# A change to a kernel

A Trainium2 kernel in Tile. Each change is traced through the code before it is run; then its result is given, and at the end why.

## The inputs

From the reference program:

~~~python
D_MODEL = 1024
BATCH = 1
SEQ = 1024
DEPTH = 2
N_MIXERS = 2
NORM_EPS = 1e-5
DILATED_GROUPS = ((128, 1), (512, 4), (2048, 16))
N_GROUPS = len(DILATED_GROUPS)
ATTN_HEADS = 8
HEAD_DIM = D_MODEL // ATTN_HEADS
ATTN_WIDTH = ATTN_HEADS * HEAD_DIM
ATTN_IN = N_GROUPS * 3 * ATTN_WIDTH
ATTN_BLOCK = 128
ROPE_THETA = 10000.0
GLA_HEADS = 4
GLA_KEY_DIM = D_MODEL // 2
GLA_VAL_DIM = D_MODEL
GLA_DK = GLA_KEY_DIM // GLA_HEADS
GLA_DV = GLA_VAL_DIM // GLA_HEADS
GLA_GATE_RANK = 16
GLA_GATE_NORMALIZER = 16.0
GLA_CHUNK = 64
GLA_IN = 2 * GLA_KEY_DIM + 2 * GLA_VAL_DIM + GLA_GATE_RANK
D_FF = 4 * D_MODEL
kernel_name = "hybrid_dilated_attn_gla_sqrelu"
_drawn_inputs = setup_inputs
def setup_inputs(seed: int = 0) -> dict:
    key = jax.random.key(seed)
    ks = jax.random.split(key, 16)
    n_attn = (DEPTH + 1) // N_MIXERS
    n_gla = DEPTH // N_MIXERS
    def w(k, shape, fan_in):
        return jax.random.normal(k, shape, jnp.float32) * (fan_in ** -0.5)
    def gain(k, shape):
        return 1.0 + 0.02 * jax.random.normal(k, shape, jnp.float32)
    return {
        "x": jax.random.normal(ks[0], (BATCH, SEQ, D_MODEL), jnp.float32),
        "norm_mix_w": gain(ks[1], (DEPTH, D_MODEL)),
        "norm_mlp_w": gain(ks[2], (DEPTH, D_MODEL)),
        "final_norm_w": gain(ks[3], (D_MODEL,)),
        "attn_w_in": w(ks[4], (n_attn, D_MODEL, ATTN_IN), D_MODEL),
        "attn_w_out": w(ks[5], (n_attn, ATTN_WIDTH, D_MODEL), ATTN_WIDTH),
        "gla_w_in": w(ks[6], (n_gla, D_MODEL, GLA_IN), D_MODEL),
        "gla_w_gate_up": w(ks[7], (n_gla, GLA_GATE_RANK, GLA_KEY_DIM), GLA_GATE_RANK),
        "gla_b_gate": 0.02 * jax.random.normal(ks[8], (n_gla, GLA_KEY_DIM), jnp.float32),
        "gla_norm_w": gain(ks[9], (n_gla, GLA_DV)),
        "gla_w_out": w(ks[10], (n_gla, GLA_VAL_DIM, D_MODEL), GLA_VAL_DIM),
        "mlp_w_up": w(ks[11], (DEPTH, D_MODEL, D_FF), D_MODEL),
        "mlp_w_down": w(ks[12], (DEPTH, D_FF, D_MODEL), D_FF),
    }
def setup_inputs(seed=0):
    import zlib
    import numpy as np
    out = dict(_drawn_inputs(seed))
    spreads = {}
    factors = {'norm_mix_w': 2.924,
     'final_norm_w': 9.054,
     'gla_b_gate': 8.0,
     'gla_norm_w': 20.291,
     'norm_mlp_w': 2.728}
    for name, (base, spread) in spreads.items():
        noise = np.random.default_rng([zlib.crc32(name.encode()), seed]).standard_normal(out[name].shape)
        drawn = base * np.exp(spread * noise) if base else spread * noise
        out[name] = __import__('jax').numpy.asarray(drawn.astype(out[name].dtype))
    for name, factor in factors.items():
        out[name] = (out[name] * factor).astype(out[name].dtype)
    return out
~~~

## The kernel

This version passes the check below. Parts that the changes do not touch are left out, as marked.

~~~python
import math
from collections import deque
from contextlib import ExitStack
import concourse.bass as bass
import concourse.tile as tile
from concourse import mybir
from concourse._compat import with_exitstack
F32 = mybir.dt.float32
F32R = mybir.dt.float32r
BF16 = mybir.dt.bfloat16
U32 = mybir.dt.uint32
AF = mybir.ActivationFunctionType
# ... lines 13 to 16 left out
P = 128
# ... lines 18 to 21 left out
HEADS = 8
HD = 128
AW = HEADS * HD
NG = 3
# ... lines 26 to 36 left out
def hybrid_trunk(ctx, tc, x, norm_mix, norm_mlp, norm_fin, a_in, a_out, g_in, g_up, g_b, g_nw,
                 g_out, m_up, m_down, tab, msk, gmask, ident_d, out):
    nc = tc.nc
    pe, act, dve, pool, sp = nc.tensor, nc.scalar, nc.vector, nc.gpsimd, nc.sync
    cst = ctx.enter_context(tc.tile_pool(name="cst", bufs=1))
    wk = ctx.enter_context(tc.tile_pool(name="wk", bufs=1))
# ... lines 43 to 46 left out
        return wk.tile(shape, dt, name=name, tag="h8", bufs=12)
    def k4(shape, dt, name):
        return wk.tile(shape, dt, name=name, tag="k4", bufs=25)
    def t2(shape, dt, name):
        return wk.tile(shape, dt, name=name, tag="t2", bufs=8)
    def r6(shape, name):
        return wk.tile(shape, F32, name=name, tag="r6", bufs=1)
    def sm(shape, name):
        return wk.tile(shape, F32, name=name, tag="sm", bufs=19)
# ... lines 56 to 70 left out
    def tick():
        now[0] += 1
        run_due()
        for _ in range(rate[0]):
# ... lines 75 to 88 left out
    class Weights:
# ... lines 90 to 109 left out
        def prep(self, eng=pool):
# ... lines 111 to 126 left out
            act.activation(hi, src, AF.Copy)
# ... lines 128 to 154 left out
    def load_norm_w(row):
        t = k4([P, D], F32, "wbc")
        sp.dma_start(t, bass.AP(tensor=row.tensor, offset=row.offset, ap=[[0, P], [1, D]]))
# ... lines 158 to 162 left out
    def split(hi, lo, src, on_act=True):
        if on_act:
            act.activation(hi, src, AF.Copy)
# ... lines 166 to 170 left out
    def rstd_of(ss, n, scale):
        v, y, t = (sm([P, n], name) for name in "vyt")
        act.activation(t, ss, AF.Ln, scale=scale, bias=eps)
        dve.tensor_scalar(v, ss, scale, EPS, op0=OP.mult, op1=OP.add)
        act.activation(y, t, AF.Exp, scale=-0.5)
# ... lines 176 to 183 left out
    def row_rstd(rows):
        n = len(rows)
        ss = sm([P, n], "ss")
        for i, r in enumerate(rows):
            junk = t2([P, D], BF16, "junk")
            act.activation(junk, r, AF.Square, accum_out=ss[:, i:i + 1])
        return rstd_of(ss, n, 1.0 / D)
    def norm_scale(rows, wbc, step=512, y=None):
        y = row_rstd(rows) if y is None else y
        xn = [k4([P, D], F32, "xn") for _ in rows]
# ... lines 194 to 207 left out
    def turn_eight(srcs):
        ps = [bank("pT") for _ in range(2)]
# ... lines 210 to 218 left out
        def at(tiles, k):
            n = 4 // len(tiles)
            return tiles[k // n][:, k % n, :]
# ... lines 222 to 228 left out
    class Halves:
        def __init__(self, xs, wbc, up, spill):
# ... lines 231 to 234 left out
            self.two = lambda name, dt: [k4([P, 2, 512], dt, name) for _ in range(2)]
# ... lines 236 to 242 left out
        def turn(self, p, pairs=(0, 2, 1, 3)):
            if p % 2 == 0 and (p // 2, 0) not in self.a:
                for k in range(2):
                    self.a[p // 2, k] = self.one("a", F32)
            xn = self.xn[p]
            if self.wbc is not None:
                for c in range(2):
                    dst = self.a[p // 2, c][0][:, :, 256 * (p % 2):256 * (p % 2) + 256]
                    dst = dst.rearrange("p k (i e t) -> p k i e t", e=2, t=64)
                    cols = [512 * c + 128 * k for k in range(4)]
                    for e, ps in enumerate(turn_eight([xn[i][:, n:n + 128] for n in cols for i in range(2)])):
                        act.activation(dst[:, :, :, e, :], ps.rearrange("p (k i t) -> p k i t", k=4, i=2), AF.Copy)
                return
            for kp in pairs:
                ps = bank("pT").rearrange("p (k t) -> p k t", k=2)
                for k in range(2):
                    for i in range(2):
                        c = 256 * kp + 128 * k
                        pe.transpose(ps[:, k, 128 * i:128 * i + 128], xn[i][:, c:c + 128], ident)
                dst = self.a[p // 2, kp // 2][0][:, 2 * (kp % 2):2 * (kp % 2) + 2, 256 * (p % 2):256 * (p % 2) + 256]
                for k in range(2):
                    act.activation(dst[:, k, :], ps[:, k, :], AF.Copy, scale=self.wcol[:, 2 * kp + k:2 * kp + k + 1])
# ... lines 265 to 276 left out
        def first_high(self, c, kp):
            ps, s = self.ps[c, kp], self.up.h[("a11", "a12")[c]]
            for k in range(2):
                n = 2 * kp + k
                act.activation(s.hi[0][:, n, :256], ps[:, k, :], AF.Copy, scale=self.wcol[:, 4 * c + n:4 * c + n + 1])
# ... lines 282 to 287 left out
        def first_keep(self, c, kp):
            ps, a = self.ps.pop((c, kp)), self.a[0, c]
            for k in range(2):
                n = 2 * kp + k
                act.activation(a[0][:, n, :256], ps[:, k, :], AF.Copy, scale=self.wcol[:, 4 * c + n:4 * c + n + 1])
        def split(self, name, src, c, hi, lo):
# ... lines 294 to 297 left out
            for x, t in pieces(c, src, s.hi):
                act.activation(t, x, AF.Copy)
            for x, t, r in pieces(c, src, s.hi, s.lo):
                dve.tensor_tensor(r, x, t.bitcast(F32), op=OP.subtract)
        def combine(self, c, to, x, y, op):
            for t, u, v in pieces(c, to, x, y):
                dve.tensor_tensor(t, u, v, op=op)
        def cut(self, name, c):
            a = self.a
            src = {"a11": a.get((0, 0)), "a12": a.get((0, 1)), "a22": a.get((1, 1)),
                   "s1": getattr(self, "s1", None), "s2": getattr(self, "s2", None),
                   "s3": a.get((1, 0)), "s4": a.get((0, 1))}[name]
# ... lines 310 to 324 left out
        def middle(self, tb):
            if tb == 3:
                self.turn(0)
# ... lines 328 to 330 left out
            elif tb == 5:
                self.turn(1)
# ... lines 333 to 335 left out
            elif tb == 7:
                self.turn(2)
# ... lines 338 to 351 left out
        def finish(self):
# ... lines 353 to 363 left out
            self.turn(3)
# ... lines 365 to 421 left out
        def finish_keys(self, low_rank):
# ... lines 423 to 432 left out
            self.turn(2)
# ... lines 434 to 442 left out
            self.turn(3)
# ... lines 444 to 507 left out
    class Ahead:
        def __init__(self, take, raw, out):
# ... lines 510 to 512 left out
            for p in range(AHEAD):
                self.plan(p)
        def plan(self, p):
# ... lines 516 to 530 left out
            def cut(hi, lo, src, *stored):
                act.activation(hi, src, AF.Copy)
# ... lines 533 to 561 left out
        def step(self):
            late = list(self.behind)
            self.behind.clear()
            for fn in late:
# ... lines 566 to 568 left out
    class Trickle:
        def __init__(self, out):
# ... lines 571 to 573 left out
            for p in range(GH):
                self.plan(p)
# ... lines 576 to 581 left out
        def rows(self, k):
            if k < 0:
                return
            raw, scale = self.raw.pop(k), gnw[:, k % 2:k % 2 + 1]
            both = [k4([P, D], F32R, n) for n in ("whi", "wlo")]
            act.activation(both[0], raw, AF.Copy, scale=scale)
            def rest():
                dve.scalar_tensor_tensor(both[1], raw, scale, both[0].bitcast(F32), op0=OP.mult, op1=OP.subtract)
                for t, to in zip(both, wout[k]):
                    sp.dma_start(to, t.bitcast(F32))
            self.behind.append(rest)
        def plan(self, p):
            r = {}
            def load():
                t = wk.tile([P, 3, 4, DK], F32, name="traw", tag="r6", bufs=1)
                x = t2([P, 4, DK], F32, "traw1")
                r.update(b11=t[:, 0], b12=t[:, 1], b22=t[:, 2], b21=x)
                for n, (k, b) in (("b11", (0, 0)), ("b21", (1, 0)), ("b22", (1, 1)), ("b12", (0, 1))):
                    sp.dma_start(r[n], cols(g_in, 512 * b + DK * p, DK, 4 * k, 4))
            def cut(src, hi, lo, i, j):
                both = k4([P, 2, 4, DK], F32R, "tb")
                h, l = both[:, 0], both[:, 1]
                act.activation(h, r[src], AF.Copy)
                def rest():
                    dve.tensor_tensor(l, r[src], h.bitcast(F32), op=OP.subtract)
                    for t, n, k in ((h, hi, i), (l, lo, j)):
                        sp.dma_start(self.out[p][PARTS.index(n)][:, 512 * k:512 * k + 512]
                                     .rearrange("p (a b) -> p a b", a=4), t.bitcast(F32))
                self.behind.append(rest)
            def less(a, b, c):
                dve.tensor_tensor(r[a], r[b], r[c], op=OP.subtract)
            def d():
                cut("b22", "d", "d", 0, 1)
                less("b11", "b12", "b11")
            def three():
                cut("b11", "bh", "bl", 1, 1)
                less("b12", "b22", "b12")
                less("b22", "b22", "b11")
            def four():
                cut("b22", "bh", "bl", 0, 0)
                less("b21", "b21", "b22")
            self.todo.extend((lambda: (load(), self.rows(2 * p - 2)), lambda: self.rows(2 * p - 1),
                              lambda: cut("b11", "ah", "al", 0, 0),
                              lambda: cut("b21", "ah", "al", 1, 1),
                              d, three,
                              lambda: (four(), self.load_rows(2 * p)),
                              lambda: cut("b12", "gh", "gl", 0, 0),
                              lambda: (cut("b21", "gh", "gl", 1, 1), self.load_rows(2 * p + 1))))
# ... lines 630 to 634 left out
    def raw_k4():
        return [k4([P, 4, 256], F32, "praw") for _ in range(2)]
# ... lines 637 to 639 left out
    class Up:
# ... lines 641 to 649 left out
        def load(self, p):
            if p < NP:
                self.raw[p] = [k4([P, 4, 256], F32, "raw") for _ in range(2)]
# ... lines 653 to 664 left out
        def cut(self, hi, lo, src):
            act.activation(hi, src, AF.Copy)
# ... lines 667 to 726 left out
        def copy(self, p, name):
            e = t2([P, 512], F32, name)
            act.activation(e, self.st[p]["X"], AF.Copy)
# ... lines 730 to 752 left out
        def add(self, p, s):
            st = self.st[p]
            if s == 1:
                c = st["c11"] = t2([P, 512], F32, "c11")
# ... lines 757 to 759 left out
            else:
                c = st["c12"] = t2([P, 512], F32, "c12")
# ... lines 762 to 827 left out
    og = [drp.tile([S, NG, HD + 2], F32, name=f"og{h}") for h in range(HEADS)]
# ... lines 829 to 832 left out
    vscr = drp.tile([S, NG, AW], F32, name="vscr")
    rscr = drp.tile([S], F32, name="rscr")
    qks = [[drp.tile([P, 2, 512], F32, name=f"qks{h}_{i}") for i in range(2)] for h in range(GH)]
    gks = [drp.tile([P, 4, S], F32, name=f"gks{h}") for h in range(GH)]
    zscr, gscr, uscr = (drp.tile([S, D], F32, name=n) for n in ("zscr", "gscr", "uscr"))
    wpre = [[[drp.tile([P, 1024], F32, name=f"wp{i}_{p}_{n}") for n in PARTS] for p in range(AHEAD)] for i in range(3)]
    wout = [tuple(drp.tile([P, D], F32, name=f"wo{k}_{n}") for n in range(2)) for k in range(KT)]
    gnw = masks[:, 132:134]
    class Values:
# ... lines 842 to 886 left out
        def rounded(self, n):
# ... lines 888 to 891 left out
            act.activation(hi, t, AF.Copy)
# ... lines 893 to 898 left out
        def product(self, n, blocks=range(4), apart=False):
# ... lines 900 to 902 left out
            if fresh and m == 0 and blocks[0] == 0:
                self.acc[s] = [bank("p" + s) for _ in range(4)]
# ... lines 905 to 914 left out
        def copy(self, name, s, t):
# ... lines 916 to 919 left out
            else:
                c = t2([P, 512], F32, name)
            act.activation(c, self.acc[s][t], AF.Copy)
            self.c[name, t] = c
        def add(self, name, s, t, g):
# ... lines 925 to 927 left out
            row = 512 * half + 128 * t
            sp.dma_start(self.put(g)[row:row + 128, 512 * quad:512 * quad + 512], c)
# ... lines 930 to 967 left out
    class RawValues(Values):
# ... lines 969 to 973 left out
        def copy(self, name, s, t):
# ... lines 975 to 978 left out
            else:
                c = t2([P, 512], F32, name)
            act.activation(c, self.acc[s][t], AF.Copy, scale=self.root(name, t))
# ... lines 982 to 986 left out
    def at(t, fn, rank=5):
        agenda.setdefault(t, []).append((rank, fn))
    def advance():
        clock[0] += 1
        for _, fn in sorted(agenda.pop(clock[0], []), key=lambda e: e[0]):
# ... lines 992 to 998 left out
    def load_values(g, h):
        v = k4([P, NB, HD], F32, "v")
        c = slice(HD * h, HD * h + HD)
        if g == 0:
            sp.dma_start(v, vscr.rearrange("(b p) g c -> p b g c", p=P)[:, :, 0, c])
        elif g == 1:
            for b in range(2):
                sp.dma_start(v.rearrange("p (r b) c -> p r b c", b=2)[:, :, b, :],
                             vscr[512 * b:512 * b + 512].rearrange("(p r) g c -> p r g c", r=4)[:, :, 1, c])
        else:
            src = vscr.rearrange("(m j q e) g c -> q m j e g c", j=4, q=2, e=2)
            for q in range(2):
                sp.dma_start(v[64 * q:64 * q + 64].rearrange("p (j e) c -> p j e c", e=2), src[q][:, :, :, 2, c])
        return v
    scale = HD ** -0.5
    class Attention:
        def __init__(self, g, h, qT, kT):
            self.g, self.h, self.qT, self.kT, self.st = g, h, qT, kT, {}
        def scores(self, j):
            ps = bank("pS").rearrange("p (i k) -> p i k", i=2)
            for i in range(2):
                b = 2 * j + i
                k0, n, m0 = keys_of(self.g, b)
                pe.matmul(ps[:, i, :128 * n], self.qT[:, 128 * b:128 * b + 128], self.kT[:, k0:k0 + 128 * n],
                          start=True, stop=True)
            self.st[j] = ps
        def soft(self, j):
            ps = self.st[j]
            tile_ = k4([P, 2, 512], F32, "pt")
            pt = tile_[:, 0, :].rearrange("p (i k) -> p i k", i=2)
            if j % 2 == 0:
                self.row = t2([P, 4, HD + 2], F32, "orow")
            for i in range(2):
                k0, n, m0 = keys_of(self.g, 2 * j + i)
                r = 2 * (j % 2) + i
                m = self.row[:, r, HD + 1:HD + 2]
                dve.tensor_tensor_reduce(pt[:, i, :128 * n], ps[:, i, :128 * n], masks[:, m0:m0 + 128 * n],
                                         -scale, 1e38, op0=OP.add, op1=OP.min, accum_out=m)
                act.activation(pt[:, i, :128 * n], pt[:, i, :128 * n], AF.Exp, scale=-1.0,
                               bias=m, accum_out=self.row[:, r, HD:HD + 1])
            self.st[j] = tile_, self.row
        def turn(self, j):
            tile_, row = self.st[j]
            pt = tile_[:, 0, :].rearrange("p (i k) -> p i k", i=2)
            ps = bank("pP")
            n = 0
            for i in range(2):
                for s in range(keys_of(self.g, 2 * j + i)[1]):
                    pe.transpose(ps[:, 128 * n:128 * n + 128], pt[:, i, 128 * s:128 * s + 128], ident)
                    n += 1
            act.activation(tile_[:, 1, :128 * n], ps[:, :128 * n], AF.Copy)
        def values(self, j):
            tile_, row = self.st.pop(j)
            g, h = self.g, self.h
            if j % 2 == 0:
                self.po = bank("pO").rearrange("p (b d) -> p b d", d=HD)
            po = self.po
            n = 0
            for i in range(2):
                k0, nk, _ = keys_of(g, 2 * j + i)
                for s in range(nk):
                    pe.matmul(po[:, 2 * (j % 2) + i, :], tile_[:, 1, 128 * n:128 * n + 128], self.v[:, k0 // 128 + s, :],
                              start=(s == 0), stop=(s == nk - 1))
                    n += 1
            if j % 2:
                act.activation(row[:, :, 0:HD], po, AF.Copy)
                to = og[h][:, g, :]
                if g == 0:
                    sp.dma_start(to.rearrange("(b p) c -> p b c", p=P)[:, 2 * j - 2:2 * j + 2, :], row)
                else:
                    for n in range(2):
                        sp.dma_start(to.rearrange("(b p r) c -> r p b c", p=P, r=4)[j - 1 + n],
                                     row[:, 2 * n:2 * n + 2, :])
        def plan(self, c, points, turn, values):
            def get():
                self.v = load_values(self.g, self.h)
            at(c + points[0] - 2, get)
            for j in range(4):
                t = c + points[j]
                at(t, lambda j=j: self.scores(j), 2)
                at(t + 1, lambda j=j: self.soft(j), 2)
                at(c + turn[j], lambda j=j: self.turn(j), 3)
                at(c + values[j], lambda j=j: self.values(j), 4)
    class Classes(Attention):
        def scores(self, j):
            if j:
                return
            self.ps = bank("pS").rearrange("p (b k) -> p b k", k=64)
            for b in range(8):
                for e in range(2):
                    sl = slice(128 * b + 64 * e, 128 * b + 64 * e + 64)
# ... lines 1090 to 1104 stand in the diff
            ps = bank("pP")
            for i in range(4):
                sl = slice(128 * i, 128 * i + 128)
                pe.transpose(ps[:, sl], self.pt[:, 0, sl], ident)
            act.activation(self.pt[:, 1, :], ps, AF.Copy)
        def values(self, j):
            if j < 3:
                return
            self.po = [bank("pO").rearrange("p (j d) -> p j d", d=HD) for _ in range(2)]
            for i in range(4):
                for q in range(2):
                    k = slice(64 * q, 64 * q + 64)
                    for e in range(2):
                        pe.matmul(self.po[q][64 * e:64 * e + 64, i, :],
                                  self.pt[k, 1, 128 * i + 64 * e:128 * i + 64 * e + 64], self.v[k, 2 * i + e, :],
# ... lines 1120 to 1128 stand in the diff
        def __init__(self, h):
            self.h = h
            self.raw, self.part, self.t, self.st = {}, {}, {}, {}
            self.count = HEADS * NG
            self.w = a_in.rearrange("(kt p) (b c) -> p kt b c", p=P, c=AW)
            self.dst = {}
        def load(self, p):
            if p < self.count:
                h, g = divmod(p, NG)
                self.raw[p] = [k4([P, 4, 256], F32, "raw") for _ in range(2)]
                for k in range(2):
                    for b in range(2):
                        sp.dma_start(self.raw[p][k][:, :, 128 * b:128 * b + 128],
                                     self.w[:, 4 * k:4 * k + 4, 3 * g + b, HD * h:HD * h + HD])
        def column(self, p, b, half, bank_, e):
            h, g = divmod(p, NG)
            c = t2([P, 512], F32, "c")
            w = t2([P, 512], F32, "cw")
            dve.tensor_tensor(c, bank_, e, op=OP.add)
            sp.dma_start(w[0:64, :], c[64:128, :])
            sp.dma_start(w[64:128, :], c[0:64, :])
            def turn():
                sl = slice(512 * half, 512 * half + 512)
                if (p, b) not in self.dst:
                    self.dst[p, b] = k4([P, S], F32, ("qT", "kT")[b])
                dst = self.dst[p, b]
                dve.tensor_tensor(w, w, ctab[:, 1, sl], op=OP.mult)
                dve.tensor_tensor(c, c, ctab[:, 0, sl], op=OP.mult)
                if g == 0:
                    dve.tensor_tensor(dst[:, sl], c, w, op=OP.add)
                else:
                    r = 4 if g == 1 else 16
                    n = 512 // r
                    o = dst.rearrange("p (r m) -> p r m", r=r)[:, :, n * half:n * half + n]
                    dve.tensor_tensor(o, c.rearrange("p (m r) -> p r m", r=r),
                                       w.rearrange("p (m r) -> p r m", r=r), op=OP.add)
            at(clock[0] + (3 if p == self.count - 1 and half else 4), turn, 6)
        def remain(self, fn):
            if self.behind:
                at(clock[0] + 1, fn, 8)
            else:
                fn()
        behind = False
        def plan(self, p):
            c = 14 * p
            st = self.st.setdefault(p, {})
            self.behind = True
            def keep(b, name):
                def fn():
                    e = t2([P, 512], F32, name)
                    act.activation(e, st[b], AF.Copy)
                    st[name] = e
                return fn
            at(c + 3, keep("X", "e1"), 0)
            at(c + 5, lambda: self.column(p, 0, 0, st["Y"], st["e1"]), 1)
            at(c + 7, keep("V", "e5"), 0)
            at(c + 9, keep("X", "e2"), 0)
            at(c + 11, lambda: self.column(p, 1, 0, st["V"], st["e2"]), 1)
            at(c + 13, keep("X", "e3"), 0)
            at(c + 13, lambda: self.column(p, 1, 1, st["X"], st["e5"]), 1)
            at(c + 15, lambda: self.column(p, 0, 1, st["Z"], st["e3"]), 1)
            if p == 0:
                for s, t in ((4, 1), (6, 3), (5, 5)):
                    at(c + t, lambda s=s: self.stage(p, s), 7)
            at(c + 3, lambda: self.load(p + 1))
            for s, t in ((0, 8), (1, 9), (2, 10), (3, 11), (4, 14), (6, 15), (5, 17)):
                at(c + t, lambda s=s: self.stage(p + 1, s), 7)
        def run_head(self, p):
            self.plan(p)
# ... lines 1198 to 1204 left out
        def follow(self, p, c, points=POINTS):
            h, g = divmod(p, NG)
# ... lines 1207 to 1209 left out
            at(c + points[0][0], begin, 0)
            a.plan(c, *points)
    def merge_load(h, half):
        rows = (h8([P, 4, NG, HD + 2], F32, "rows") if h == HEADS - 1 and half else
                r6([P, 4, NG, HD + 2], "rows"))
        sp.dma_start(rows, og[h][512 * half:512 * half + 512].rearrange("(t p) g c -> p t g c", p=P))
        return rows
    def merge_weights(rows):
        d = sm([P, 4, NG], "md")
        e = sm([P, 4, NG], "me")
        z = sm([P, 4], "mz")
        dve.tensor_reduce(z, rows[:, :, :, HD + 1], axis=AX.X, op=OP.min)
        dve.tensor_tensor(d, z.unsqueeze(2).to_broadcast([P, 4, NG]), rows[:, :, :, HD + 1], op=OP.subtract)
        act.activation(e, d, AF.Exp)
        return d, e, z
    def merge_shares(rows, d, e, z):
        dve.tensor_tensor(d, e, rows[:, :, :, HD], op=OP.mult)
        dve.tensor_reduce(z, d, axis=AX.X, op=OP.add)
        dve.reciprocal(z, z)
        dve.tensor_tensor(e, e, z.unsqueeze(2).to_broadcast([P, 4, NG]), op=OP.mult)
    def merge_scale(rows, e, t):
        for g in range(NG):
            act.activation(rows[:, t, g, 0:HD], rows[:, t, g, 0:HD], AF.Copy, scale=e[:, t, g:g + 1])
    def merge_join(rows, eng):
        o = t2([P, 4, HD], F32, "om")
        eng.tensor_tensor(o, rows[:, :, 0, 0:HD], rows[:, :, 1, 0:HD], op=OP.add)
        eng.tensor_tensor(o, o, rows[:, :, 2, 0:HD], op=OP.add)
        return o
    def merge(rows, d, e, z):
        merge_shares(rows, d, e, z)
        o12 = rows.rearrange("p t g c -> p (t g) c")[:, :, 0:HD]
        dve.tensor_tensor(o12, o12, e.rearrange("p t g -> p (t g)").unsqueeze(2).to_broadcast([P, NG * 4, HD]),
# ... lines 1242 to 1244 left out
        rows, part = {}, {}
# ... lines 1246 to 1269 left out
    def merged(h, half, o):
        if h < HEADS - 1:
            sp.dma_start(oscr[512 * half:512 * half + 512, HD * h:HD * h + HD].rearrange("(b p) c -> p b c", p=P), o)
# ... lines 1273 to 1281 left out
    def plan_merges(h, c):
        rows, part = {}, {}
        def load(half):
            rows[half] = merge_load(h, half)
        def weigh(half):
            part[half] = merge_weights(rows[half])
        def join(half):
            del part[half]
            merged(h, half, merge_join(rows.pop(half), dve))
        for half in range(2):
            t = c + 9 + 11 * half
            at(t, lambda half=half: load(half))
            if half and h == HEADS - 2:
                t += 9
            at(t + 4, lambda half=half: weigh(half), 9)
            at(t + 5, lambda half=half: merge_shares(rows[half], *part[half]), 9)
            for n in range(4):
                at(t + 6 + n, lambda half=half, n=n: merge_scale(rows[half], part[half][1], n), 9)
            at(t + 10, lambda half=half: join(half), 9)
    vals = RawValues(a_in, [(3 * g + 2) * AW for g in range(NG)], lambda g: vscr[:, g, :])
    warm = t2([P, 512], F32, "warm")
# ... lines 1303 to 1306 left out
    wcol = sm([P, KT], "wcol")
    x0 = [[k4([P, D], F32, "x0") for _ in range(2)] for _ in range(NB // 2)]
    def load_x0(p, i, sl=slice(0, D), eng=sp):
        eng.dma_start(x0[p][i][:, sl], x[0, 256 * p + 128 * i:256 * p + 128 * i + 128, sl])
    wrow = t2([P, 512], F32, "wrow")
# ... lines 1312 to 1334 left out
    def squares(half):
        ss = sums[half] = sm([P, 4], "ss")
        for t in range(4):
            row = x0[2 * half + t // 2][t % 2]
            if t % 2:
                dve.scalar_tensor_tensor(k4([P, D], F32, "junk"), row, 1.0, row, op0=OP.mult, op1=OP.mult,
                                         accum_out=ss[:, t:t + 1])
            else:
                act.activation(t2([P, D], BF16, "junk"), row, AF.Square, accum_out=ss[:, t:t + 1])
    def roots(half):
        y = vals.roots[half] = rstd_of(sums[half], 4, 1.0 / D)
    def spread(half):
        ps = bank("pT")
        pe.transpose(ps[:4, :P], vals.roots[half], ident)
        t = t2([P, 512], F32, "rrow")
        act.activation(t[:4, :P], ps[:4, :P], AF.Copy)
# ... lines 1351 to 1353 left out
    act.activation(wcol, ps[:, :KT], AF.Copy)
# ... lines 1355 to 1359 left out
    act.activation(th[:, 1, :], vals.cut[0][1][:, 1, :], AF.Copy)
# ... lines 1361 to 1384 left out
    hs.turn(1, (2, 3))
    hs.cut("a12", 1)
    hs.turn(1, (0, 1))
# ... lines 1388 to 1393 left out
    hs.turn(2, (0, 2))
    vals.product(0, [3], True)
    hs.turn(2, (1, 3))
# ... lines 1397 to 1401 left out
    hs.turn(3)
# ... lines 1403 to 1460 left out
        if n == vals.STEPS - 4:
            ctab = h8([P, 2, S], F32, "tab")
            sp.dma_start(ctab[:, 0, :], tab[:, 0, :])
            sp.dma_start(ctab[0:64, 1, :], tab[64:128, 1, :])
            sp.dma_start(ctab[64:128, 1, :], tab[0:64, 1, :])
        if n == vals.STEPS - 3:
            rrow = k4([P, S], F32, "rrow")
            sp.dma_start(rrow, bass.AP(tensor=rscr.tensor, offset=rscr.offset, ap=[[0, P], [1, S]]))
            for c in range(2):
                dve.tensor_tensor(ctab[:, c, :], ctab[:, c, :], rrow, op=OP.mult)
        if n == vals.STEPS - 2:
            heads = Heads(vals.h)
            heads.load(0)
            heads.stage(0, 0)
            heads.stage(0, 1)
        if n == vals.STEPS - 1:
            heads.stage(0, 2)
            heads.stage(0, 3)
        vals.sums(n)
        vals.prep(n + 2)
        vals.load(n + 5)
        vals.product(n)
    for t in range(4):
        vals.add("c21", "B", t, NG - 1)
    class Turned:
        def __init__(self, o, src_x):
            self.o, self.n, self.src_x, self.loaded = o, 0, src_x, set()
            self.xs = [h8([P, 2, D], F32, "xs") for _ in range(4)]
            self.t = tuple([h8([P, 4, 512], F32R, n) for _ in range(2)] for n in ("oTh", "oTl"))
        def load_x(self, tb):
            if tb < NB and tb not in self.loaded:
                self.loaded.add(tb)
                sp.dma_start(self.xs[tb // 2][:, tb % 2, :], self.src_x[128 * tb:128 * tb + 128, :])
        def parts(self, tb, k):
            return tuple(t[tb // 4][:, k, 128 * (tb % 4):128 * (tb % 4) + 128] for t in self.t)
        def turn(self, p):
            if self.n == p < 4:
                self.n += 1
                t = self.o[p]
                hi, lo = (t[p // 2][:, :, 256 * (p % 2):256 * (p % 2) + 256].rearrange(
                    "p k (i e t) -> p k i e t", e=2, t=64) for t in self.t)
                for e, ps in enumerate(turn_eight([t[:, i, 128 * k:128 * k + 128] for k in range(4) for i in range(2)])):
                    split(hi[:, :, :, e, :], lo[:, :, :, e, :], ps.rearrange("p (k i t) -> p k i t", k=4, i=2))
    ol = []
    turned = Turned(ol, x[0])
# ... lines 1506 to 1512 stand in the diff
            c = 14 * p
            at(c + 3, lambda: (ol.extend(ahead_h8(0)), W.dma(), W.dma()), 0)
            at(c + 4, lambda: (W.dma(), W.dma()), 0)
            for t in (6, 8, 9, 10):
                at(c + t, lambda: W.prep(dve), 7)
            at(c + 8, lambda: turned.turn(0), 7)
            at(c + 9, lambda: (turned.load_x(0), turned.load_x(1)))
            at(c + 11, lambda: turned.turn(1), 7)
        heads.run_head(p)
    def drain_to(mark):
        while mark not in reached:
            steps.popleft()()
            now[0] += 1
            run_due()
    def tail():
        c = clock[0]
        heads.follow(heads.count - 1, c, ((7, 7, 8, 8), (11, 11, 12, 12), (13, 13, 14, 14)))
        ol.extend(ahead_h8(1))
        load, start, finish = merges(HEADS - 1, merged)
        rows = {}
        def early(half):
            t = rows[half] = h8([P, 4, 512], F32, "ol2")
            sp.dma_start(t[:, :, 0:384], oscr[512 * half:512 * half + 512, 512:896].rearrange("(b p) c -> p b c", p=P))
        def turn(half, h):
            t_head(h, half, rows[half][:, :, HD * (h - 4):HD * (h - 4) + HD])
        def weights():
            W.early = RAW
        at(c + 1, lambda: early(0))
        at(c + 8, weights)
        at(c + 14, lambda: early(1))
        for t, half, h in ((10, 0, 4), (12, 0, 5), (14, 0, 6), (22, 1, 4), (24, 1, 5), (26, 1, 6)):
            at(c + t, lambda half=half, h=h: turn(half, h))
        at(c + 16, lambda: (load(0), load(1)), 9)
        for half, t in ((0, 22), (1, 26)):
            at(c + t, lambda half=half: start(half), 9)
        for half, t in ((0, 24), (1, 28)):
            at(c + t, lambda half=half: finish(half), 9)
        steps.extend([advance] * 44)
    tail()
    def out_proj(layer, wbc_row, o, up):
        xs, load_x = o.xs, o.load_x
        load_x(0)
        load_x(1)
        rate[0] = 2 - layer
        W.limit = 4
        W.early = RAW if layer else 0
        W.second = pool if layer else dve
        if not layer:
            o.turn(0)
# ... lines 1562 to 1571 left out
        def last_block(w):
            ps = [bank("pd") for _ in range(2)]
# ... lines 1574 to 1586 left out
        for tb in range(NB):
            if tb % 2 == 0 and not layer:
                o.turn(tb // 2 + 1)
# ... lines 1590 to 1616 left out
    class Down:
# ... lines 1618 to 1674 left out
        def product(self, n, blocks=range(4)):
# ... lines 1676 to 1678 left out
            if fresh and m == 0:
                self.acc[s] = [bank("p" + s) for _ in range(4)]
# ... lines 1681 to 1727 left out
        def hook(self, n):
            if n == 40:
                self.wbc = load_norm_w(self.next_norm)
            if self.spill is not None:
# ... lines 1732 to 1739 left out
                if n in (45, 46):
                    self.halves.turn(n - 45)
# ... lines 1742 to 1752 left out
            elif n >= 52:
                for t in (2 * (n - 52), 2 * (n - 52) + 1):
                    self.fin[t] = (sm([P, 2], "ss"), k4([P, D], F32, "fin"))
                    self.half_out(t, 1)
        def half_out(self, t, n):
# ... lines 1758 to 1760 left out
            junk = t2([P, 512], F32, "junk")
            act.activation(junk, r, AF.Square, accum_out=ss[:, n:n + 1])
# ... lines 1763 to 1765 left out
        def run_end(self):
# ... lines 1767 to 1776 left out
            def root(t):
                ss = self.fin[t][0]
                v, y, r = chain[t] = tuple(sm([P, 1], n) for n in "vyt")
                act.activation(r, ss[:, 0:1], AF.Ln, scale=1.0 / D, bias=ss[:, 1:2])
                dve.tensor_scalar(v, ss[:, 0:1], 1.0 / D, ss[:, 1:2], op0=OP.mult, op1=OP.add)
                act.activation(y, r, AF.Exp, scale=-0.5)
# ... lines 1783 to 1788 left out
            def upper(t, y):
                o = self.fin[t][1][:, 512:]
                act.activation(o, o, AF.Copy, scale=y)
# ... lines 1792 to 1820 left out
    def gate_loads():
        sp.dma_start(gm, gmask)
        sp.dma_start(bgate, g_b[0].rearrange("(h p) -> p h", p=P))
        low["raw"] = t2([P, KT, RANK], F32, "lraw")
        sp.dma_start(low["raw"], cols(g_in, 3072, RANK))
        low["up"] = t2([P, 512], F32, "gup")
        for i in range(6):
            sp.dma_start(low["up"][RANK * i:RANK * i + RANK, :], g_up[0])
    def gate_weights():
        gc = low["gc"] = wk.tile([P, 1024], F32R, name="gc", tag="r6", bufs=1)
        up = low.pop("up")
        act.activation(gc[:96, 0:512], up[:96, :], AF.Copy)
# ... lines 1833 to 1836 left out
        def thrice(dst, src):
# ... lines 1838 to 1840 left out
            act.activation(dst[:, :, :, :RANK], src, AF.Copy)
# ... lines 1842 to 1845 left out
        d = t2([P, 4, RANK], F32, "ld")
        dve.tensor_tensor(d, raw[:, 4:, :], raw[:, :4, :], op=OP.subtract)
        low["wd"] = t2([P, 4, 96], F32R, "lwd")
        thrice(low["wd"], d)
    class Keys(Up):
# ... lines 1851 to 1854 left out
        def keep(self, p, b, half, x, y):
            c = t2([P, 512], F32, "qk")
# ... lines 1857 to 1879 left out
    def low_rank(half):
# ... lines 1881 to 1888 left out
        act.activation(o[:96], ps[:96, :], AF.Copy)
# ... lines 1890 to 1894 left out
    dec = [sm([P, 3, NB], "dec") for _ in range(GH)]
    class Gate:
# ... lines 1897 to 1902 left out
        def first(self):
# ... lines 1904 to 1906 left out
            act.activation(m, z, AF.Identity, bias=bgate[:, self.h:self.h + 1])
            act.activation(a, m, AF.Abs)
            act.activation(a, a, AF.Exp, scale=-1.0)
            act.activation(a, a, AF.Ln, bias=1.0)
# ... lines 1911 to 1913 left out
        def exp(self, o, t, sign):
            act.activation(o, t, AF.Exp, scale=sign / GNORM)
# ... lines 1916 to 1923 left out
        def third(self):
            self.eb = k4([P, 2, 512], F32, "eb")
            self.es = t2([P, 512], F32, "es")
# ... lines 1927 to 1951 left out
        def store(self):
            to = gks[self.h][:, :, 512 * self.half:512 * self.half + 512]
            sp.dma_start(to[:, 0:2, :], self.eb)
            sp.dma_start(to[:, 2:4, :], self.qk)
        def plan(self, *when):
            for t, fn in zip(when, (self.first, self.second, self.third, self.load, self.keys, self.store)):
                at(t, fn, 8)
    class Silu:
# ... lines 1960 to 1964 left out
        def first(self):
            self.d = k4([P, 2, 512], F32, "gd")
            act.activation(self.d, self.z, AF.Exp, scale=-1.0)
        def second(self):
            dve.tensor_scalar(self.d, self.d, 1.0, 3e38, op0=OP.add, op1=OP.min)
        def third(self):
            e = self.e = k4([P, 2, 512], F32, "ge")
            act.activation(e, self.d, AF.Ln)
            act.activation(e, e, AF.Exp, scale=-1.0)
# ... lines 1974 to 1983 left out
        def plan(self, t):
            for n, fn in self.parts():
                at(t + n, fn, 8)
# ... lines 1987 to 1999 left out
    for n, (h, half) in enumerate(((0, 1), (1, 1), (0, 0), (1, 0))):
        Gate(h, half).plan(*(c + 16 + 3 * n + t for t in (0, 1, 3, 1, 5, 6)))
# ... lines 2002 to 2007 left out
    for t, h, half in ((0, 2, 1), (2, 3, 1), (3, 2, 0), (10, 3, 0)):
        Gate(h, half).plan(*(c + t + i for i in (0, 1, 2, 2, 4, 5)))
    for t, i, q in ((7, 0, 0), (9, 1, 0), (13, 0, 1), (15, 2, 0), (17, 3, 0)):
        Silu(i, q).plan(c + t)
    AM = []
    class Pair:
# ... lines 2014 to 2024 left out
        def apart(name):
            return [k4([P, NB, P], F32, name) for _ in range(2)]
# ... lines 2027 to 2036 left out
        def scores(self, j):
            for i in range(2):
                ps = bank("pA").rearrange("p (b c) -> p b c", c=P)
                for n in range(4):
                    b = 4 * j + n
                    pe.matmul(ps[:, n, :], self.k_m[i][:, b, :], self.q_m[i][:, b, :], start=True, stop=True)
                dve.copy_predicated(AM[i][:, 4 * j:4 * j + 4, :], gm[:, None, :].to_broadcast([P, 4, P]), ps)
        def turn(self, j):
            if j == 0:
                self.kd = [k4([P, NB, DK], F32, "kd") for _ in range(2)]
            for i in range(2):
                pk = bank("pk").rearrange("p (b d) -> p b d", d=DK)
                for n in range(4):
                    pe.transpose(pk[:, n, :], self.kT[i][:, 4 * j + n, :], ident)
                act.activation(self.kd[i][:, 4 * j:4 * j + 4, :], pk, AF.Copy)
        def update(self, b):
# ... lines 2053 to 2059 left out
            for i in range(2):
                new = self.Sb[:, i, b % 2, :]
                if b == 0:
                    act.activation(new, ps[:, i, :], AF.Copy)
# ... lines 2064 to 2067 left out
        def output(self, b):
            po = bank("pO").rearrange("p (i d) -> p i d", i=2)
            ss = sm([P, 2], "gss")
            for i in range(2):
                if b:
                    pe.matmul(po[:, i, :], self.q_s[i][:, b, :], self.st.pop((b, i)), start=True, stop=False,
                              skip_group_check=True)
                pe.matmul(po[:, i, :], AM[i][:, b, :], self.v(i, b), start=b == 0, stop=True, skip_group_check=True)
            for i in range(2):
                junk = t2([P, DV], F32, "gj")
                act.activation(junk, po[:, i, :], AF.Square, accum_out=ss[:, i:i + 1])
            return po, ss
        def root(self, ss):
            v, y, t = (sm([P, 2], n) for n in "vyt")
            dve.tensor_scalar(v, ss, 1.0 / DV, EPS, op0=OP.mult, op1=OP.add)
            act.activation(t, v, AF.Ln)
            act.activation(y, t, AF.Exp, scale=-0.5)
            return v, y, t
        def flush(self):
            if self.open is None:
                return
            b, po, (v, r, t) = self.open
# ... lines 2090 to 2096 left out
            for i in range(2):
                dve.scalar_tensor_tensor(self.y[b // 2][:, b % 2, DV * i:DV * i + DV], po[:, i, :], r[:, i:i + 1],
                                         self.G[b // 4][:, b % 4, DV * i:DV * i + DV], op0=OP.mult, op1=OP.mult)
        def step(self, b):
            po, ss = self.output(b)
            self.update(b + 1)
            self.flush()
            self.open = b, po, self.root(ss)
    one, two = Pair(0), Pair(2)
    def clear_scores():
        for _ in range(2):
# ... lines 2108 to 2116 left out
    for t, fn in ((19, lambda: one.load_keys(("k_m", "q_m", "kT"), Pair.joined)),
# ... lines 2118 to 2124 left out
                  (25, lambda: (one.turn(0), one.scores(0))),
                  (26, lambda: one.scores(1)),
                  (26, lambda: one.turn(1)),
# ... lines 2128 to 2147 left out
    def turn(p):
        ol[p] = one.y.pop(p)
        turned.turn(p)
# ... lines 2151 to 2154 left out
    turn(0)
    one.step(3)
    later = [
        lambda: one.step(4),
        lambda: (turn(1), one.step(5)),
        lambda: one.step(6),
        lambda: (turn(2), one.step(7), two.load_keys(("k_m", "q_m"), Pair.apart)),
        lambda: (one.flush(), two.load_keys(("kT", "q_s"), Pair.apart)),
        lambda: None,
        lambda: turn(3),
        lambda: (two.scores(0), two.turn(0), two.load_gates(0)),
        lambda: (two.scores(1), two.turn(1), two.update(0)),
# ... lines 2167 to 2182 left out
    def at_step(n):
        later[n]()
        for fn in extra.get(n, ()):
# ... lines 2186 to 2192 left out
def _tables():
    import numpy as np
    inv = (10000.0 ** (-np.arange(0, HD, 2, dtype=np.float64) / HD)).astype(np.float32)
# ... lines 2196 to 2227 left out
~~~

## The check

Each version is built for the chip and then run in the instruction-level simulator with its race detector on. The run must end, and the outputs must be finite and agree with the reference within bounds. A version can fail by a data race, a semaphore race, a deadlock, NaN or inf, wrong values, a read of memory that it has not written, or a refusal by the build. The simulator fills memory that was never written with NaN and refuses most reads of bytes that still belong to an earlier tile. Tile gives a tile its slot at its first write; tiles of one tag take their slots in the order in which the code first writes them, while other ready work may be reordered; a deadlock over slots is found when the kernel is built. The race detector takes semaphore waits and drains, with what follows from them, as order. Queue order serves between TensorE's matmuls and transposes, except in the row-tile case below; on another engine it does not order a compute instruction's write after an earlier compute instruction's read, whatever the distance. It also counts as data races, when nothing orders them, two engines on one PSUM bank and 32-partition quadrant, reads included; two matmuls from different row tiles of one tiling mode into one bank and quadrant; and two Pool instructions in which different Q7 cores both read or both write the same 16 partitions, the cores being counted from each operand's start partition. A wait on an engine's compute instruction covers its earlier compute instructions. Most reads of SBUF or PSUM bytes last written under another tensor's name are refused, padding included.

## Change 1, to the kernel above

~~~diff
--- before.py
+++ after.py
@@ -1090,15 +1090,15 @@
                     pe.matmul(self.ps[64 * e:64 * e + 64, b, :], self.qT[:, sl], self.kT[:, sl], start=True, stop=True,
                               tile_position=(0, 64 * e))
             self.pt = k4([P, 2, 512], F32, "pt")
-            self.rows = [t2([P, 4, HD + 2], F32, "orow") for _ in range(2)]
+            self.marks = sm([P, 2, 4, 2], "mark")
         def soft(self, j):
             pt = self.pt[:, 0, :].rearrange("p (b k) -> p b k", k=64)
             for q in range(2):
-                b, row = 2 * j + q, self.rows[q]
-                m = row[:, j, HD + 1:HD + 2]
+                b, row = 2 * j + q, self.marks[:, q, j, :]
+                m = row[:, 1:2]
                 dve.tensor_tensor_reduce(pt[:, b, :], self.ps[:, b, :], masks[:, 256:320], -scale, 1e38,
                                          op0=OP.add, op1=OP.min, accum_out=m)
-                act.activation(pt[:, b, :], pt[:, b, :], AF.Exp, scale=-1.0, bias=m, accum_out=row[:, j, HD:HD + 1])
+                act.activation(pt[:, b, :], pt[:, b, :], AF.Exp, scale=-1.0, bias=m, accum_out=row[:, 0:1])
         def turn(self, j):
             if j < 3:
                 return
@@ -1120,9 +1120,22 @@
                                   start=True, stop=True, tile_position=(64 * q, 64 * e))
             to = og[self.h][:, 2, :].rearrange("(m j q e) c -> q e m j c", j=4, q=2, e=2)
             for q in range(2):
-                act.activation(self.rows[q][:, :, 0:HD], self.po[q], AF.Copy)
+                row = t2([P, 4, HD + 2], F32, "orow")
+                dve.tensor_copy(row[:, :, HD:], self.marks[:, q])
+                act.activation(row[:, :, 0:HD], self.po[q], AF.Copy)
                 for e in range(2):
-                    sp.dma_start(to[q, e], self.rows[q][64 * e:64 * e + 64])
+                    sp.dma_start(to[q, e], row[64 * e:64 * e + 64])
+        def plan(self, c, points, turn, values):
+            late = 14 * NG if self.h < HEADS - 3 else 0
+            def get():
+                self.v = load_values(self.g, self.h)
+            at(c + (late + 4 if late else points[0] - 2), get)
+            for j in range(4):
+                t = c + points[j]
+                at(t, lambda j=j: self.scores(j), 2)
+                at(t + 1, lambda j=j: self.soft(j), 2)
+            at(c + (late + 6 if late else turn[3]), lambda: self.turn(3), 3)
+            at(c + (late + 8 if late else values[3]), lambda: self.values(3), 4)
     class Heads(Up):
         SLOTS = (0, 1, 3, 2, 6, 4, 5)
         flat = HEADS * NG
@@ -1506,7 +1519,7 @@
     for p in range(heads.count):
         h, g = divmod(p, NG)
         if g == 1 and h:
-            plan_merges(h - 1, 14 * p)
+            plan_merges(h - 1, 14 * p + (30 if h < HEADS - 2 else 0))
         if p == heads.count - 1:
             for k in range(0, KT, 2):
                 add_rows(a_out, k)
~~~

### Trace

1. The hunks, in order.
   - `Classes.scores`: two `t2` tiles `orow` (130 x 4 floats) give way to one `sm` tile `marks`, `[P, 2, 4, 2]`.
   - `soft`: the minimum and the exp sum go to `marks[:, q, j, 1:2]` and `[..., 0:1]`.
   - `values`: `orow` is made per `q`, gets its last two columns by `dve.tensor_copy`, its first 128 by ACT, and leaves by DMA.
   - New `Classes.plan`: for heads 0 to 4 (`self.h < HEADS - 3`), `late = 42` and the v load, turn and values move to c+46, c+48 and c+50.
   - `plan_merges`: start 30 ticks later while `h < HEADS - 2`, so for merged heads 0 to 4. It touches `r6` (one slot), `sm`, `t2`, `og`, `oscr`.

2. Indexing of `marks`. `row = self.marks[:, q, j, :]` is `[P, 2]` and `m = row[:, 1:2]` is `[P, 1]`, fit for `accum_out` and for ACT's bias. First trip j=0, q=0 fills floats 0 and 1; j=1, q=1 fills floats 10 and 11; the last, j=3, q=1, fills 14 and 15. All sixteen are written on 128 partitions, because the scores cover both `64 * e` halves. The old layout had the sum at HD and the minimum at HD+1; `row[:, :, HD:] = marks[:, q]` copies `[P, 4, 2]` in that order. The merge reads column HD+1 as the minimum and HD as the sum, which agrees.

3. Are all bytes of the new `orow` written before the DMA? Columns 128 and 129 come from DVE, columns 0 to 127 from ACT, and `to[q, e]` sends 64 partitions of 4 x 130. Both writers precede the DMA in code, and Tile tracks the tile's accesses. The DVE copy is fp32 SBUF to SBUF from partition 0. `marks` holds 16 floats, no larger than `dec` (24 floats) of the same tag, so the slot size does not grow.

4. Does `plan` run the right pieces? `turn` returns for j < 3 and `values` returns for j < 3, so calling only j=3 drops nothing. The loops for scores and soft are unchanged, with `j=j` bound. With `late` zero, `points[0] - 2`, `turn[3]` and `values[3]` are the old ticks. The state used late (`self.pt`, `self.marks`, `self.v`) belongs to one `Classes` object per head; `begin`'s body is left out.

5. Does the merge still load `og` after the late values write it in code? The call to `follow` in `run_head` is left out. The tail uses `c = clock[0]` for the last product, which fits c = 14(p+1). For head h', p = 3h'+2, so c = 42h'+42 and values fall at 42h'+92. The merge of h' is planned with p = 3h'+4: 42h'+56+30+9 = 42h'+95 for half 0. Head 0: 92 before 95. Head 2: 176 before 179. Head 4: 260 before 263. Head 5 keeps both old ticks: 266 (taking values at c+14) before 14*19+9 = 275. If c were the smaller 14p, the margin grows. The two limits, `h < HEADS - 3` on the head and `h < HEADS - 2` on the follower, select the same heads.

6. Does a consumer read `oscr` before the late merges write it? Head 4 half 1 joins at 254+20+10 = 284. The tail's `early(0)` reads columns 512:896 at about 337, after it. `ahead_h8(0)` is left out but is called at 14*p+3 in the guarded last hunk; head 3 has joined at 242. The order holds on the printed lines.

7. The `r6` tag has one slot. A merge half holds it from t to t+10. Merged head 0: 95 to 105, then 106 to 116; head 1 begins at 137. Head 4: 263 to 273, then 274 to 284. Head 5 is not delayed and begins at 275, so two `rows` tiles overlap in code order for the first time. Can this deadlock?
   - Head 5's load at 275 must await the release of head 4's half 1, whose last reader is `merge_join` at 284.
   - Emitted between are head 5's weigh at 279, shares at 280 and scales from 281, all dependent on the waiting load.
   - They do not feed head 4's join. Its `z`, `d`, `e` are first written at 278, ahead of head 5's at 279 in `sm`, and shares and scales make no tile. Its `om` in `t2` is at 284, ahead of head 5's at 285.
   - Other `t2` tiles in 275 to 284 (`c`, `cw`, the e copies, `orow`) read PSUM, DMA or attention data, not those rows. No `marks` is first written in 279 to 284: head 5's falls near 260, head 6's near 302.
   - If ready work may be reordered past instructions that lack a slot, head 4's DVE and ACT work can proceed ahead of head 5's. No cycle appears; the overlap costs time. A strictly code-ordered DVE queue would have stuck at 279.

8. Head 5's half 1 loads at 286, after its half 0 joins at 285. Head 6 starts at 317, and the tail's `load(0)` at about 352 follows head 6's last join at 347. No further overlap.

9. Longer lives in `k4`. `pt` now lives from about c+8 to c+50, one extra slot of 25, while v moves to c+46 and is no longer held early. The next head's `Classes` has its scores from c+50, so at most a brief double. Could v wait on a slot that `pt` holds? Only if 24 other live tiles stood before it whose release needs code after v; printed holders (raw, qT, kT, pt, v) come to about 14, and the parts in left-out lines are not countable. The growth is one tile.

10. `t2` and `sm`. The two `orow` tiles are now live only around the values, which lowers `t2` pressure. `sm` gains one `marks`, plus three more merge tiles near 279, out of 19; the printed holders in that phase (two merge sets, `marks`) are under ten.

11. PSUM. The late turn takes `pP` at 42h+90 and the values take two `pO` banks at 42h+92. Group 1 of the next head uses c = 42h+70, its values ending near 42h+90; the next `pO` user is past 42h+105. The matmuls in `values` keep their positions, and their operands are unchanged in bytes. The PSUM section of the Trainium skill makes any two engines on one bank and quadrant a collision; Tile orders those accesses through the bank tile, moved or not. `vscr` is complete before the heads start attention and no printed line rewrites it, so the later v load reads the same values.

12. Weighing. Indexing, shapes, coverage and the `og` order close on printed lines. The riskiest new access is head 5's `r6` load at 275, issued while head 4's second half holds the only slot; it closes because `merge_join(rows.pop(half), dve)` of head 4 needs nothing behind that load. The remaining doubt is a slot deadlock from `r6` or the one extra `k4` tile. The forecast is a pass.

Verdict before the run: it passes the check (chance of passing: 71 in 100).

### Result

The version deadlocked.

~~~text
DeadlockException: Deadlock detected!
Tile rows_6923 (needed by I-6924, InstDMACopy from kernel.py::1228) is waiting for a slot of tag 'r6' of pool 'wk' (bufs=1); all of that tag's slots are held by rows_6904.
If the tiles on a line above must be live at the same time, raise bufs= for their tag or give some of them another tag.
  line 2237, in kernel: with _tile.TileContext(nc) as tc:
~~~

## Trying a fix

Line 1228 is the `rows` load of `merge_load`; `r6` has bufs=1. With `+ 30`, merged head 4 starts from 14*16+30 = 254: half 1 loads at 274 and is joined at 284. Head 5 keeps 14*19 = 266, so its half 0 loads at 275. These are likely rows_6904 and rows_6923. Head 5's weigh (279), shares (280) and scales (from 281) then stand in the code before head 4's join. No second slot wait is listed, so the release is likely held by that order, against step 7's reliance on reordering. The changed `plan_merges` call set it off. One repair is to put head 5's load behind 284. Head 4 cannot move enough: its values come at about 260 and two halves need 22 ticks. Head 5 has room until head 6 loads at 317.

~~~diff
--- before.py
+++ after.py
@@ -1520,5 +1520,5 @@
         h, g = divmod(p, NG)
         if g == 1 and h:
-            plan_merges(h - 1, 14 * p + (30 if h < HEADS - 2 else 0))
+            plan_merges(h - 1, 14 * p + (30 if h < HEADS - 2 else 10 if h == HEADS - 2 else 0))
         if p == heads.count - 1:
             for k in range(0, KT, 2):
~~~

Head 5 now loads at 285 and 296 and joins at 295 and 306, between head 4's join at 284 and head 6's load at 317, so no two `rows` overlap on the printed ticks. Its `oscr` columns are stored before the tail reads them at about 337. The late turns of heads 0 to 4 stood before the reported wait in code. A fault in `k4`, `t2` or `sm` through left-out lines may still show, but a pass is likelier. Chance of passing: 80 in 100.

The patched version passed the check.

The run confirms that starting head 5's merge 10 ticks later removes the reported wait; the patched version was not run on a chip. The patch cures the fault and keeps all of the change, giving up only head 5's earlier merge. The run does not by itself show what held head 4's join; "held by that order" is likely. The figure of "about 260" rests on the left-out call to `follow`.

## Why change 1 failed

The deciding rule is likely one-slot sharing on queues held to code order: the message gives the single slot, and a strictly code-ordered DVE queue sticks at head 5's weigh at 279, ahead of head 4's join at 284. Before the change no merge's start was delayed, so one merge's halves were joined before the next merge loaded.

Why head 4's readers cannot free the slot is not named in the message. Head 5's weigh, shares and scales do not feed head 4's join, but on queues held to code order their place in the code alone holds it. Another possible closing edge is `t2`: head 4's `om` at 284 must follow the `cw` tiles of the columns at 277, 279 and 281, whose first writes, `sp.dma_start(w[0:64, :], c[64:128, :])`, come behind the blocked `sp` load. This supposes that those DMAs cannot pass the blocked load in the ordering, which nothing printed shows, and no run tested that edge alone.

On a chip. The build stops while the instructions are being ordered, so no program exists and nothing reaches a chip.

The trace in hindsight. Step 7 found the overlap with correct ticks, then closed it wrongly: "No cycle appears; the overlap costs time." It assumed that everything head 4's join needs could be moved ahead of the blocked load. It compared `om` only with head 5's `om`, and dismissed the `cw` tiles because they do not read those rows. In `column`, each `cw` is first written by an `sp` DMA, and those of this span come in the code after the blocked `sp` load and before `om`, which has the same tag. That was enough to keep the suspicion open before the run.

Step 12's reason, that the join "needs nothing behind that load", is not borne out by the run.

Step 6 stopped at head 4, although columns 512:896 of `oscr` hold heads 4 to 6. Head 6's second half joins at 347, before `early(1)` at about 350, so that order holds, also in the patched version. Step 5 took `values[3]` as 14 from the tail's tuple; `POINTS` is not printed.

Step 11's "the next `pO` user is past 42h+105" is false for head 4 on the same figures: head 5 is not late, so its values come at about 266, which is 42h+98. They still follow head 4's at about 260, so this did not decide the result.

To carry over. When a change delays some users of a `bufs=1` tag and not the next, list each tile's first write and last reader in ticks at the boundary between them. Keep a deadlock open as a possibility unless everything that this last reader needs can proceed without the waiting tile. That includes the earlier first writes in the tags it needs, and any of these that are DMAs behind the blocked one on its queue.
